# A change to a kernel

A Trainium2 kernel in raw Bass. Each change is traced through the code before it is run; then its result is given, and at the end why.

## The inputs

From the reference program:

~~~python
D_MODEL = 1024
BATCH = 1
SEQ = 256
DEPTH = 1
N_BRANCH = 4
BRANCH_W = D_MODEL // 2
DN_HEADS = 4
DN_DK = BRANCH_W // DN_HEADS
DN_DV = BRANCH_W // DN_HEADS
DN_CHUNK = 64
CONV_W = 4
GM_GROUPS = 4
GM_CH = BRANCH_W // GM_GROUPS
GM_CHUNK = 128
SW_HEADS = 8
SW_KV_HEADS = 2
SW_HD = BRANCH_W // SW_HEADS
SW_WINDOW = 128
SW_BLOCK = 128
MEM_LEN = 256
XM_HEADS = 4
XM_HD = BRANCH_W // XM_HEADS
EPS = 1e-6
NEG_INF = -1e30
IN_SPLITS = [
    3 * BRANCH_W,
    BRANCH_W,
    DN_HEADS,
    DN_HEADS,
    2 * BRANCH_W,
    BRANCH_W,
    SW_HEADS * SW_HD,
    SW_KV_HEADS * SW_HD,
    SW_KV_HEADS * SW_HD,
    BRANCH_W,
    XM_HEADS * XM_HD,
    BRANCH_W,
    N_BRANCH * D_MODEL,
]
D_IN = sum(IN_SPLITS)
DEPTH_2 = 2
N_MIXERS = 2
RMS_EPS = 1e-6
FFN_HIDDEN = 2816
Q_BLOCK = 128
NEG = -1e30
MLA_HEADS = 16
MLA_Q_LORA = 384
MLA_KV_LORA = 256
MLA_NOPE = 64
MLA_ROPE = 32
MLA_V = 64
ROPE_THETA = 10000.0
NSA_HEADS = 16
NSA_GROUPS = 4
NSA_QK = 64
NSA_V = 64
def setup_inputs(seed=0):
    out = dict(first_inputs(seed))
    for name, value in second_inputs(seed + 1).items():
        if name != "x":
            out[name + "_2"] = value
    return out
def setup_inputs(seed=0):
    import zlib
    import numpy as np
    out = dict(_drawn_inputs(seed))
    spreads = {}
    factors = {'norm_mem': 5.956,
     'sinks': 6.086,
     'ffn_norm_a_2': 8.0,
     'mix_norm_2': 8.0,
     'ffn_norm_b_2': 8.0,
     'final_norm_2': 32.648,
     'mla_q_norm_2': 8.0,
     'mla_kv_norm_2': 8.0,
     'nsa_cmp_pos_k_2': 22.44,
     'nsa_cmp_pos_v_2': 30.912,
     'rel_bias_2': 4.884}
    for name, (base, spread) in spreads.items():
        noise = np.random.default_rng([zlib.crc32(name.encode()), seed]).standard_normal(out[name].shape)
        drawn = base * np.exp(spread * noise) if base else spread * noise
        out[name] = __import__('jax').numpy.asarray(drawn.astype(out[name].dtype))
    for name, factor in factors.items():
        out[name] = (out[name] * factor).astype(out[name].dtype)
    return out
~~~

## The kernel

This version passes the check below. Parts that the changes do not touch are left out, as marked.

~~~python
import numpy as np
from contextlib import ExitStack
import concourse.bass as bass
from concourse import mybir
F32 = mybir.dt.float32
F32R = mybir.dt.float32r
ALU = mybir.AluOpType
ACT = mybir.ActivationFunctionType
AX = mybir.AxisListType
P = 128
S = 256
TT = S // P
D = 1024
# ... lines 14 to 22 left out
NBR = 4
# ... lines 24 to 36 left out
def plan():
# ... lines 38 to 41 left out
    t += ["ba"] + [f"dn{j}" for j in range(6)]
# ... lines 43 to 61 left out
NARROW_ONLY = {f"{n}{j}" for n in ("xmq", "swq", "gmu", "gmz") for j in range(2)} | {f"dn{j}" for j in range(6)} \
# ... lines 63 to 122 left out
def lay_out(a):
# ... lines 124 to 154 left out
    for j in range(6):
        put(f"dn{j}", cols(w_in, o_qkv + CW * j))
    for n in range(NBR):
# ... lines 158 to 168 left out
        for i in range(FT):
            put(f"f{f}g{i}", cols(g, CW * i))
            put(f"f{f}u{i}", cols(u, CW * i))
            put(f"f{f}d{i}", cols(d[CW * i:CW * (i + 1)], 0, D))
    put("mlain0", cols(win_m, 0))
    put("mlain1", cols(win_m, CW))
    rope = win_m[:, 640:672]
    last = np.concatenate([win_m[:, 512:640], np.zeros((D, 64), np.float32), rope, rope[:, 16:],
                           rope[:, :16]], axis=1)
    put("mlain2", cols(last, 0))
    q = wuq.reshape(MLA_QL, MLA_H, MLA_N + MLA_R)
    nope, rope = (np.ascontiguousarray(v).reshape(MLA_QL, -1) for v in (q[:, :, :MLA_N], q[:, :, MLA_N:]))
    put("uq0", cols(rope.reshape(MLA_QL, 4, 4, MLA_R).transpose(0, 2, 1, 3).reshape(MLA_QL, 512), 0, 512))
    for j in range(2):
        put(f"uq{j + 1}", cols(nope, 512 * j, 512))
    kv = wukv.reshape(MLA_KVL, MLA_H, 2, 64)
    put("uk", cols(np.ascontiguousarray(kv[:, :, 0]).reshape(MLA_KVL, D), 0, D))
    put("uv", cols(np.ascontiguousarray(kv[:, :, 1]).reshape(MLA_KVL, D), 0, D))
    for n, name in enumerate(("nkc", "nvc", "nks", "nvs", "nkw", "nvw")):
        put(name, cols(win_n, D + CW * n))
    put("ng", narrow(win_n, 2560, 3 * NSA_H))
    vec = np.zeros((P, NVEC), np.float32)
    for name, v in (("pre", a["norm_pre"][0]), ("mem", a["norm_mem"][0]), ("fa0", a["ffn_norm_a_2"][0]),
                    ("fa1", a["ffn_norm_a_2"][1]), ("mx0", a["mix_norm_2"][0]), ("mx1", a["mix_norm_2"][1]),
                    ("fb0", a["ffn_norm_b_2"][0]), ("fb1", a["ffn_norm_b_2"][1]),
                    ("qn", a["mla_q_norm_2"][0]), ("kvn", a["mla_kv_norm_2"][0]),
                    ("conv", a["conv_w"][0])):
        v = v.reshape(-1, P).T
        vec[:, VEC[name]:VEC[name] + v.shape[1]] = v
    row = np.zeros((P, NROW), np.float32)
    for name, v in (("onorm", a["dn_norm"][0]), ("gmn", a["gm_norm"][0]), ("bs", a["spatial_b"][0].reshape(-1)),
                    ("dtb", np.tile(a["dt_bias"][0], TT)), ("alog", np.tile(a["a_log"][0], TT)),
                    ("sink", a["sinks"][0])):
        row[:, ROW[name]:ROW[name] + v.shape[0]] = v[None, :]
    con, level, hot = constants()
    con[:, CON["gains"]:CON["gains"] + NVEC] = vec
    tok = lambda v: v[0].reshape(TT, P, D).transpose(1, 0, 2)
    blk = lambda w: w[0].reshape(CMP_L // 2, P, P).transpose(1, 0, 2).reshape(P, TW)
    pos = lambda p: p[0].reshape(CMP_L // 2, P).T
    tbl = np.full((BUCKETS + 1, NSA_H), NEG, np.float32)
    tbl[:BUCKETS] = a["rel_bias_2"]
    arrays = {
        "stream": stream, "x": tok(a["x"]), "mem": tok(a["mem"]),
        "first": np.concatenate([a["mem"][0].T.reshape(KC, P, S).transpose(1, 0, 2).reshape(P, 4, 2 * S),
                                 stream[0].reshape(P, 4, TW // 4)], axis=2), "row": row, "con": con,
        "level": level, "hot": hot,
        "spatial": a["spatial_w"][0].transpose(1, 0, 2), "bucket_bias": tbl,
        "post": np.broadcast_to(a["norm_post"][0], (P, D)),
        "final": np.broadcast_to(a["final_norm_2"], (P, D)),
        "w1": np.stack([blk(a["nsa_cmp_w1_k_2"]), blk(a["nsa_cmp_w1_v_2"])], axis=1),
        "w2": np.stack([a["nsa_cmp_w2_k_2"][0], a["nsa_cmp_w2_v_2"][0]], axis=1),
        "pos": np.stack([pos(a["nsa_cmp_pos_k_2"]), pos(a["nsa_cmp_pos_v_2"])], axis=1),
    }
    return {k: np.ascontiguousarray(v, dtype=np.float32) for k, v in arrays.items()}
def build(nc, A, out):
    ctx = ExitStack()
    with ctx:
        def sb(name, shape, dt=F32):
            return ctx.enter_context(nc.sbuf_tensor(name, shape, dt))
        def sem(name):
            return ctx.enter_context(nc.semaphore(name))
        raw = [sb(f"raw{i}", [P, TW]) for i in range(SLOTS)]
        high = [sb(f"high{i}", [P, TW + 32], F32R) for i in range(SLOTS)]
        low = [sb(f"low{i}", [P, TW + 32], F32R) for i in range(SLOTS)]
        x = sb("x", [P, TT, D])
        xs = sb("xs", [P, TT, D])
        nt = sb("nt", [P, 2, KC, S], F32R)
        nth, ntl = nt[:, 0], nt[:, 1]
        row = sb("row", [P, NROW])
        con = sb("con", [P, NCON])
        vec = con[:, CON["gains"]:CON["gains"] + NVEC]
        small = sb("small", [P, 960])
        SCR = 14336
        with nc.sbuf_tensor("scr_a", [P, 2048], F32), nc.sbuf_tensor("nt_y", [P, 2, KC, S], F32R) as nt_y, \
                nc.sbuf_tensor("scr_b", [P, 3072], F32), nc.sbuf_tensor("nt_m", [P, 2, KC, S], F32R) as nt_m:
            pass
        with nc.sbuf_tensor("scr_c", [P, 7456], F32), nc.sbuf_tensor("sw_keys", [P, 1024], F32R) as sw_keys, \
                nc.sbuf_tensor("sw_queries", [P, 2048], F32R) as sw_queries:
            pass
        with nc.sbuf_tensor("scr_d", [P, 2048], F32), nc.sbuf_tensor("ns_queries", [P, 4096], F32R) as ns_queries, \
# ... lines 249 to 257 stand in the diff
        hth = sb("hth", [P, 2, S], F32R)
        htl = sb("htl", [P, 2, S], F32R)
        sb("rest_of_line", [P, 8])
        late = sb("late", [P, 7168])
        ps = [ctx.enter_context(nc.psum_tensor(f"ps{i}", [P, 512], F32)) for i in range(4)]
        gate_ps = ctx.enter_context(nc.psum_tensor("ps4", [P, 1024], F32))
        up_ps = ctx.enter_context(nc.psum_tensor("ps6", [P, 1024], F32))
        ps += [b[:, 512 * i:512 * i + 512] for b in (gate_ps, up_ps) for i in range(2)]
        line = nc.dram_tensor("bias_by_distance", (NSA_H, 2 * S), F32).ap()
        def carve(memory, sizes, base=0):
            got, at = {}, base
            for name, size in sizes:
                got[name] = memory[:, at:at + size]
                at += size
            assert at <= memory.shape[1], (at, sizes)
            return got
        def c_(name, w):
            return con[:, CON[name]:CON[name] + w]
        ident, upto, ones = (c_(n, P) for n in ("ident", "upto", "ones"))
        causal, window = c_("causal", 256), c_("window", 256)
        used_small = [0]
        def tiny(w):
            used_small[0] += w
            assert used_small[0] <= 960
            return small[:, used_small[0] - w:used_small[0]]
        def r3(ap, a):
            return ap.rearrange("p (a b) -> p a b", a=a)
        def vcol(name, c):
            return vec[:, VEC[name] + c:VEC[name] + c + 1]
        def rowof(name, w):
            return row[:, ROW[name]:ROW[name] + w]
        at_buf = carve(scr, [("s", 1024), ("p", 1024)])
        at_s = [at_buf["s"][:, 0:512], at_buf["s"][:, 512:1024], xs[:, 0, 0:512]]
        at_p = [at_buf["p"][:, 512 * i:512 * i + 512] for i in range(2)]
        xm = carve(scr, [("k", 1024), ("v", 1040), ("q", 1024), ("z", 1024), ("y", 1024)], 2048)
        sw = carve(scr, [("v", 272), ("k", 1024), ("q", 2048), ("z", 1024), ("y", 1024)], 7184)
        gm = carve(scr, [("u", 1024), ("z", 1024), ("v", 1024), ("w", 512), ("wt", 512), ("sq", 1024)], 2048)
        dn = carve(scr, [("cin", 3120), ("cact", 3072), ("tok", 3072), ("kb", 1024), ("rw", 512),
                         ("kt", 1024), ("qt", 1024), ("qgt", 512), ("kd", 512)])
        mg = carve(scr, [("sg", 2048), ("prod", 2048), ("m", 2048), ("o", 2048), ("post", 1024)])
        ff = carve(scr, [("sg", 512), ("h", 512), ("g", 512), ("u", 512)])
        ml = carve(scr, [("buf", 2048), ("q", 4096), ("k", 4096), ("y", 2048), ("v1", 1040)])
        mlc = carve(late, [("rot", 512), ("kr", 512)], 1280)
# ... lines 301 to 308 stand in the diff
        nl["xv"] = nl["y"][:, 0:1280]
        ns.update(carve(nl["w1"], [("kw", 2048), ("vs", 528), ("vw", 528), ("new", 512)]))
        nt_ = carve(late, [("hot", 512), ("tbl", 16)], 2304)
        nt_["line"] = nt_["hot"]
        sems = {}
        def s_(name):
            if name not in sems:
                sems[name] = ctx.enter_context(nc.semaphore(name))
            return sems[name]
        raw_here = [s_(f"raw_here{i}") for i in range(SLOTS)]
        w_high, w_low, w_used = s_("w_high"), s_("w_low"), s_("w_used")
        bank_done = [s_("bank_done0"), s_("bank_done1")]
        def val(base, i):
            return base if i is None else i[0] * i[1] + base
        def by(i, step):
            return None if i is None else (i, step)
        def high_of(t, c=slice(0, TW)):
            at = 32 * ((t % SLOTS + (PLAN[t] in NARROW_ONLY)) % 2)
            return high[t % SLOTS][:, at + c.start:at + c.stop]
        def low_of(t, c=slice(0, TW)):
            at = 32 * ((SLOTS + t % SLOTS + (PLAN[t] in NARROW_ONLY or PLAN[t] in GATE_AND_UP)) % 2)
            return low[t % SLOTS][:, at + c.start:at + c.stop]
        def few_columns(tile):
            chunks = tile[:, 0:KC * P].rearrange("p (k w) -> p k w", k=KC)
            return chunks[:, :, 0:P // 2], chunks[:, :, P // 2:P]
        def split_high(act, t, i=None):
            act.wait_ge(raw_here[t % SLOTS], val(16 * (t // SLOTS + 1), by(i, 16)))
            if t >= SLOTS:
                act.wait_ge(w_used, val(t - SLOTS + 1, by(i, SLOTS)))
            if i is None and PLAN[t] == "ng":
                nc.scalar.activation(few_columns(high_of(t))[0], few_columns(raw[t % SLOTS])[0], ACT.Copy).then_inc(w_high, 1)
                return
            n = TW if i is not None else USED.get(PLAN[t], TW)
            nc.scalar.activation(high_of(t, slice(0, n)), raw[t % SLOTS][:, 0:n], ACT.Copy).then_inc(w_high, 1)
        def split_low(dve, t, i=None):
            dve.wait_ge(w_high, val(t + 1, by(i, SLOTS)))
            if i is None and PLAN[t] == "ng":
                rounded, rest = few_columns(high_of(t))
                nc.vector.tensor_tensor(rest, few_columns(raw[t % SLOTS])[0], rounded.bitcast(F32),
                                        ALU.subtract).then_inc(w_low, 1)
                return
            n = TW if i is not None else USED.get(PLAN[t], TW)
            nc.vector.tensor_tensor(low_of(t, slice(0, n)), raw[t % SLOTS][:, 0:n],
                                    high_of(t, slice(0, n)).bitcast(F32), ALU.subtract).then_inc(w_low, 1)
        def split_low_half(dve, t, half):
            if half == 0:
                dve.wait_ge(w_high, t + 1)
            c = slice(TW // 2 * half, TW // 2 * half + TW // 2)
            ins = nc.vector.tensor_tensor(low_of(t, c), raw[t % SLOTS][:, c], high_of(t, c).bitcast(F32),
                                          ALU.subtract)
            if half:
                ins.then_inc(w_low, 1)
        def plain_free(name):
            return UNIT[name] // 2
        def bank_of(name):
            return 4 + UNIT[name] % 2
        class Chain:
            def __init__(self, eng, name):
                self.eng, self.sem, self.n = eng, s_(name), 0
            def mark(self, ins):
                ins.then_inc(self.sem, 1)
                self.n += 1
            def link(self, ins):
                self.mark(ins)
                self.eng.wait_ge(self.sem, self.n)
            def join(self):
                self.eng.wait_ge(self.sem, self.n)
        as3 = lambda ap, n: ap.rearrange("p (t c) -> p t c", t=n)
        NTM, NTY = (nt_m[:, 0], nt_m[:, 1]), (nt_y[:, 0], nt_y[:, 1])
        TURNS = {
            "pre": (xs, 8, "pre", nth, ntl),
            "ym": (as3(xm["y"], TT), 4, None, yth[:, 0], ytl[:, 0]),
            "yc": (as3(sw["y"], TT), 4, None, yth[:, 2], ytl[:, 2]),
            "ya": (as3(dn["kt"], TT), 4, None, yth[:, 3], ytl[:, 3]),
            "merged": (as3(mg["m"], TT), 8, None) + NTM,
            "mly": (as3(ml["y"], TT), 8, None) + NTY,
            "nsy": (as3(nl["y"], TT), 8, None) + NTY,
        }
        turn_at, n_ = {}, 0
        for name, spec in TURNS.items():
# ... lines 389 to 449 left out
        opening = r3(late[:, 0:KC * S + TW], PARTS)
# ... lines 451 to 619 left out
        def pe_plain(pe, name, kind, after=None, acts=NT_):
# ... lines 621 to 813 left out
        def pe_units(pe, first, n, lead, ready, fill=None, y=None):
# ... lines 815 to 891 left out
        def act_units(act, first, n, lead, sinks=False, y=None, splits=(), behind={}):
# ... lines 893 to 965 left out
        def dve_units(dve, ch, first, n, evac, lead, sinks=False, y=None, weigh=None, splits=()):
# ... lines 967 to 1031 left out
        d_bat = dn["kb"][0:2 * DN_H, 0:S]
        n_gt = ns["gt"][0:3 * NSA_H]
        cin = dn["cin"][:, 0:3108].rearrange("p (c t) -> p c t", c=12)
        cact = dn["cact"].rearrange("p (c t) -> p c t", c=12)
        tok = dn["tok"].rearrange("p (t c d) -> p t c d", t=TT, c=12)
        d_T, d_TT, d_P = (dn["cin"][:, 1024 * n:1024 * n + 1024] for n in range(3))
        d_E, d_Es, d_Lm = (dn["cact"][:, 1024 * n:1024 * n + 1024] for n in range(3))
        d_L, d_A = dn["kb"], dn["qt"]
        d_Lms = [d_Lm, d_Es]
        d_u, d_wt, d_S, d_vn = (dn["cact"][:, a:b] for a, b in ((0, 1024), (1024, 1536), (1536, 2048),
                                                              (2048, 2560)))
        d_qg = dn["cin"][:, 2048:2560]
        d_kbt = xs[:, 0, :]
        d_level = xs[:, 1, 0:LEVELS * P].rearrange("p (l i) -> p l i", l=LEVELS)
        d_sz = late[:, 6144:7168]
# ... lines 1047 to 1050 left out
        (dn_conv, dn_act, dn_turn, dn_tok, dn_sum, dn_ready, dn_fm, dn_fa, dn_fd, dn_absz,
         dn_exps, dn_g, dn_gcs, dn_gcd, dn_egs, dn_diff, dn_ed, dn_kk, dn_la, dn_lm, dn_p, dn_pc, dn_y,
         dn_t, dn_u, dn_uc, dn_wc, dn_o0, dn_sc, dn_vnd, dn_osum, dn_out,
         dn_level, dn_tap0, dn_bas, dn_back, dn_side, dn_gcr) = (
            s_("dn_" + n) for n in ("conv", "act", "turn", "tok", "sum", "ready", "fm", "fa", "fd",
# ... lines 1056 to 1061 left out
        kn_ = lambda t: [tok[:, t, 4 + h, :] for h in range(DN_H)]
        qn_ = lambda t: [tok[:, t, h, :] for h in range(DN_H)]
        DN_TURNS = [
            (kn_(0), dn["kt"][:, 0:512], 0), (kn_(1), dn["kt"][:, 512:1024], 1),
            (qn_(0), dn["qt"][:, 0:512], 2), (qn_(1), dn["qt"][:, 512:1024], 3),
            ([pair(dn["kb"], h) for h in range(4)], d_kbt[:, 0:512], FREE),
            ([pair(dn["kb"], 4 + h) for h in range(4)], d_kbt[:, 512:1024], 7),
            ([pair(d_qg, h) for h in range(4)], dn["qgt"], 0),
# ... lines 1070 to 1324 left out
                gate_norm(n0 + 2, i)
                split_low(dve, tb + 8, i)
                up_sum(n0 + 2, i)
                hidden(n0 + 2, i)
                split_low(dve, tb + 9, i)
                rest(n0 + 2, i)
            te, ne = tb + 3 * FT - 4, n0 + FT - 1
            split_low(dve, te + 2)
            gate_sum(ne)
            gate_norm(ne)
            split_low(dve, te + 3)
            up_sum(ne)
            hidden(ne)
            dve.wait_ge(ff_hhigh, ne + 1)
            nc.vector.tensor_tensor(htl_last, r3(ff["h"], 2), hth_last.bitcast(F32), ALU.subtract).then_inc(ff_hlow, 1)
            split_low(dve, te + 4)
            for q in range(3):
                update(q)
                if follow and q == 1:
                    split_low_half(dve, tb + 3 * FT + 1, 0)
                if q in tail:
                    tail[q]()
            if follow:
                dve_late_turn(dve, follow, range(0, 2))
            update(3)
            if follow:
                dve_late_turn(dve, follow, range(2, 4))
                split_low_half(dve, tb + 3 * FT + 1, 1)
                dve_late_turn(dve, follow, range(4, KC))
            if not follow and tb + 3 * FT + 1 < NT:
                split_low(dve, tb + 3 * FT + 1)
        mg_sig, mg_mul, mg_add, mg_post = (s_("mg_" + n) for n in ("sig", "mul", "add", "post"))
        MB = TILE[f"gate{BRANCH[1]}00"] - 6
        OUT_BANKS = (4, 5, 6, 7)
        def merged_turned(half, t):
            return turn_at["merged"] + 2 * half + t + 1
        def pe_merged_turn(pe, half, t):
            pe.wait_ge(mg_add, 4 * (NBR - 2) + 2 * half + t + 1)
            if half:
                pe.wait_ge(turn_low, merged_turned(0, t))
            for c in range(4):
                last = nc.tensor.transpose(pair(ps[2 + t], c), pair(mg["m"], 8 * half + 4 * t + c), ident)
            last.then_inc(turned, 1)
        def act_merged(act, half, t):
            act.wait_ge(turned, merged_turned(half, t))
            nc.scalar.activation(NTM[0][:, 4 * half:4 * half + 4, P * t:P * t + P], r3(ps[2 + t], 4), ACT.Copy)\
                .then_inc(turn_high, 1)
        def dve_merged(dve, half, t):
            to = (slice(None), slice(4 * half, 4 * half + 4), slice(P * t, P * t + P))
            dve.wait_ge(turn_high, merged_turned(half, t))
            nc.vector.tensor_tensor(NTM[1][to], r3(ps[2 + t], 4), NTM[0][to].bitcast(F32), ALU.subtract)\
                .then_inc(turn_low, 1)
        def pe_out(pe, j, t):
            w, k0 = slot(TILE[f"out{j}"], 4, 512), 4 * (j % 2)
            weights_here(pe, TILE[f"out{j}"])
            if j < 2:
                pe.wait_ge(turn_low, merged_turned(j, t))
            for k in range(4):
                last = split_product(ps[OUT_BANKS[2 * (j // 2) + t]][:, :], [a[:, k0 + k, P * t:P * t + P] for a in NTM],
                                     [v[:, k, :] for v in w], k0 + k == 0, k0 + k == KC - 1)
            return last
        def half_contraction(out_, t, g, tt):
            w = slot(t, 4, 512)
            for k in range(4):
                last = split_product(out_, [a[:, 4 * g + k, P * tt:P * tt + P] for a in NT_], [v[:, k, :] for v in w],
                                     g + k == 0, g == 1 and k == 3)
            return last
        def pe_merge_gates(pe, n, half):
            for g in range(2):
                t = MB + 6 * n + 3 * half + g
                weights_here(pe, t)
                for tt in range(TT):
                    if g == 0:
                        pe.wait_ge(mg_sig, 4 * n + 2 * half + tt - 1)
                    last = half_contraction(ps[4 + tt][:, :], t, g, tt)
                last.then_inc(w_used, 1)
        def pe_merge_up(pe, n, half):
            t = MB + 6 * n + 3 * half + 2
            weights_here(pe, t)
            for tt in range(TT):
                pe.wait_ge(mg_mul, 4 * n + 2 * half + tt - 1)
                last = by_token(ps[tt][:, :], slot(t, 4, 512), 0, 512, (yth[:, n], ytl[:, n]), 4, tt)
            last.then_inc(w_used, 1)
        first = [late[:, 2048:3072], dn["tok"][:, 0:1024]]
        def pe_first_gate(pe, half, g):
            t = TILE[FIRST[half][g]]
            weights_here(pe, t)
            for tt, b in enumerate(FIRST_GATE_BANKS):
                last = half_contraction(ps[b][:, :], t, g, tt)
            last.then_inc(w_used, 1)
        def pe_first_up(pe, half, tt):
            t = TILE[FIRST_UP[half]]
            weights_here(pe, t)
            last = by_token(ps[FIRST_UP_BANKS[half][tt]][:, :], slot(t, 4, 512), 0, 512, (yth[:, 0], ytl[:, 0]), 4, tt)
            if tt:
                last.then_inc(w_used, 1)
        def act_first_gates(act, half):
            act.wait_ge(w_used, TILE[FIRST[half][1]] + 1)
            for tt, b in enumerate(FIRST_GATE_BANKS):
                nc.scalar.activation(first[half][:, 512 * tt:512 * tt + 512], ps[b][:, :], ACT.Sigmoid)\
                    .then_inc(mg_sig, 1)
        def dve_first_up(dve, half):
            dve.wait_ge(w_used, TILE[FIRST_UP[half]] + 1)
            for tt, b in enumerate(FIRST_UP_BANKS[half]):
                dve.wait_ge(mg_sig, 2 * half + tt + 1)
                c = slice(512 * tt, 512 * tt + 512)
                nc.vector.tensor_tensor(first[half][:, c], ps[b][:, :], first[half][:, c], ALU.mult)\
                    .then_inc(mg_mul, 1)
        def act_merge_half(act, n, half, turned_before=False):
            t = MB + 6 * n + 3 * half
            split_high(act, t + 2)
            split_high(act, t + 3)
            act.wait_ge(w_used, t + 2)
            for tt in range(TT):
                act.wait_ge(mg_mul, 4 * (n - 1) + 2 * half + tt + 1)
                c = slice(1024 * half + 512 * tt, 1024 * half + 512 * tt + 512)
                nc.scalar.activation(mg["sg"][:, c], ps[4 + tt][:, :], ACT.Sigmoid).then_inc(mg_sig, 1)
            if turned_before:
                for tt in range(TT):
                    act_merged(act, 0, tt)
            split_high(act, t + 4)
        def dve_merge_half(dve, n, half, turned_before=False):
            t = MB + 6 * n + 3 * half
            split_low(dve, t + 2)
            split_low(dve, t + 3)
            if turned_before:
                for tt in range(TT):
                    dve_merged(dve, 0, tt)
            split_low(dve, t + 4)
            dve.wait_ge(w_used, t + 3)
            for tt in range(TT):
                q = 4 * n + 2 * half + tt
                c = slice(1024 * half + 512 * tt, 1024 * half + 512 * tt + 512)
                dve.wait_ge(mg_sig, q + 1)
                if n > 1:
                    dve.wait_ge(mg_add, 4 * (n - 2) + 2 * half + tt + 1)
                nc.vector.tensor_tensor(mg["prod"][:, c], ps[tt][:, :], mg["sg"][:, c], ALU.mult).then_inc(mg_mul, 1)
                dve.wait_ge(mg_mul, q + 1)
                old = mg["m"][:, c] if n > 1 else first[half][:, 512 * tt:512 * tt + 512]
                nc.vector.tensor_tensor(mg["m"][:, c], old, mg["prod"][:, c], ALU.add).then_inc(mg_add, 1)
        (ml_chigh, ml_sum, ml_ms, ml_rs, ml_spread, ml_rows, ml_kvm, ml_kvhigh, ml_kvlow, ml_kr,
         ml_krd, ml_qrd, ml_q, ml_qa, ml_qd, ml_ka, ml_kd, ml_va, ml_vd, ml_v) = (
            s_("ml_" + n) for n in ("chigh", "sum", "ms", "rs", "spread", "rows", "kvm", "kvhigh",
                                    "kvlow", "kr", "krd", "qrd", "q", "qa", "qd", "ka", "kd", "va", "vd", "v"))
        def uq_here(eng, j, b):
            if b:
                eng.wait_ge(w_used, TILE[f"uq{j}"] + 1)
            else:
                eng.wait_ge(ml_q, j + 1)
        def uk_here(eng, b):
            if b == 3:
                eng.wait_ge(w_used, TILE["uk"] + 1)
            else:
                eng.wait_ge(ml_q, 3 + b + 1)
        m_e, m_ms, m_rs = tiny(TT), tiny(4), tiny(4)
        m_sq, m_kv, m_kvn = r3(mlb["sq"], 5), r3(mls["kv"], 2), r3(mls["kvn"], 2)
        m_rows = mlb["rows"]
        MLA_SCALE = (MLA_N + MLA_R) ** -0.5
        mq, mk_ = r3(ml["q"], MLA_H), r3(ml["k"], MLA_H)
        mrot = r3(mlc["rot"], 2)
        cos_, sin_ = c_("cos", S), c_("sin", S)
        (ns_w1, ns_tbl, ns_line, ns_linec, ns_lined, ns_bias, ns_hid, ns_kc, ns_cmpd, ns_vc,
         ns_cs, ns_cm, ns_ce, ns_posed, ns_ct, ns_ctc, ns_co, ns_cy, ns_pos, ns_gt, ns_gate) = (
            s_("ns_" + n) for n in ("w1", "tbl", "line", "linec", "lined", "bias", "hid", "kc",
                                    "cmpd", "vc", "cs", "cm", "ce", "posed", "ct", "ctc", "co", "cy",
                                    "pos", "gt", "gate"))
        n_gate = tiny(TT * 48)
# ... lines 1492 to 1650 left out
        def _(act):
# ... lines 1652 to 1750 left out
            nc.scalar.activation(yth[:, 1], r3(gm["sq"], 4), ACT.Copy).then_inc(gm_high, 1)
# ... lines 1752 to 1755 left out
            for j in range(6):
                name = f"dn{j}"
# ... lines 1758 to 1778 left out
            for c in range(2 * DN_H):
                last = nc.scalar.activation(dn["cin"][:, 1024 + P * c:1024 + P * c + P], tok[:, 1, c, :], ACT.Square,
# ... lines 1781 to 1860 left out
            for j in range(3):
# ... lines 1862 to 1864 left out
                for c in (2 * j, 2 * j + 1):
                    src = bank[:, S * (c % 2):S * (c % 2) + S]
                    if c < 3:
                        nc.scalar.activation(ch_[:, c, :], src, ACT.Copy, scale=vcol("qn", c))
# ... lines 1869 to 1876 left out
            for j in (1, 2):
                if j == 2:
                    act.wait_ge(ml_kvm, 1)
                    nc.scalar.activation(ch_[:, 3:5, :], m_kvn, ACT.Copy).then_inc(ml_kvhigh, 1)
# ... lines 1881 to 1969 left out
        def _(dve):
# ... lines 1971 to 2071 left out
            nc.vector.tensor_tensor(ytl[:, 1], r3(gm["sq"], 4), yth[:, 1].bitcast(F32), ALU.subtract)\
# ... lines 2073 to 2075 left out
            for j in range(6):
                name = f"dn{j}"
# ... lines 2078 to 2104 left out
            for j in range(6):
                dve.wait_ge(dn_turn, j + 1)
                nc.vector.tensor_copy(tok[:, :, 2 * j:2 * j + 2, :],
# ... lines 2108 to 2112 left out
            sqb = dn["cin"][:, 0:2048].rearrange("p (t c d) -> p t c d", t=TT, c=2 * DN_H)
            ch.link(nc.vector.tensor_tensor(sqb[:, 0], tok[:, 0, 0:8, :], tok[:, 0, 0:8, :], ALU.mult))
# ... lines 2115 to 2125 left out
            for t in range(TT):
                ch.mark(nc.vector.tensor_tensor(tok[:, t, 0:8, :], tok[:, t, 0:8, :], bc(d_rs[:, 8 * t:8 * t + 8], P),
                                                ALU.mult))
            ch.join()
            kb = heads(dn["kb"])
            for t in range(TT):
                ch.mark(nc.vector.tensor_tensor(kb[:, t], tok[:, t, 4:8, :], bc(d_beta[:, 4 * t:4 * t + 4], P),
# ... lines 2133 to 2135 left out
            nc.vector.tensor_tensor(r3(dn["rw"], 4), kb[:, 1], bc(d_egc[:, 4:8], P), ALU.mult)
            nc.vector.tensor_tensor(r3(dn["kd"], 4), tok[:, 0, 4:8, :], bc(d_ekd[:, 0:4], P), ALU.mult)
            nc.vector.tensor_tensor(r3(d_qg, 4), tok[:, 1, 0:4, :], bc(d_egc[:, 4:8], P), ALU.mult)\
# ... lines 2139 to 2175 left out
            for l in range(1, LEVELS):
                if 2 < l + 1 < LEVELS - 1:
                    mask_level(l + 1)
                if l == 2:
                    for t in range(TT):
                        ch.mark(nc.vector.tensor_tensor(tok[:, t, 8:12, :], tok[:, t, 8:12, :],
# ... lines 2182 to 2208 left out
            o = dn["kt"]
# ... lines 2210 to 2256 left out
            for j in range(2):
# ... lines 2258 to 2260 left out
                for c in range(2 * j, min(2 * j + 2, 3)):
                    src = ps[bank_of(name)][:, S * (c % 2):S * (c % 2) + S]
                    last = nc.vector.scalar_tensor_tensor(out=cl_[:, c, :], in0=src, scalar=vcol("qn", c),
                                                          in1=ch_[:, c, :].bitcast(F32), op0=ALU.mult,
# ... lines 2265 to 2293 left out
            for j in (1, 2):
                if j == 2:
# ... lines 2296 to 2300 left out
                    nc.vector.tensor_tensor(cl_[:, 3:5, :], m_kvn, ch_[:, 3:5, :].bitcast(F32), ALU.subtract)\
# ... lines 2302 to 2468 left out
        def _(pe):
# ... lines 2470 to 2577 left out
            for j in range(6):
                pe_plain(pe, f"dn{j}", "F")
# ... lines 2580 to 2623 left out
            for rhs, first_pair, bank, from_act, from_dve in ((dn["qt"], 0, 3, 2, 2), (d_kbt, 0, 1, 3, 2),
                                                              (d_kbt, 4, 2, 3, 3), (dn["qt"], 4, FREE, 3, 3)):
                pe.wait_ge(dn_fa, from_act)
                pe.wait_ge(dn_fd, from_dve)
                for n in range(first_pair, first_pair + 4):
                    last = nc.tensor.matmul(pair(ps[bank], n % 4), pair(dn["kt"], n), pair(rhs, n),
# ... lines 2630 to 2710 left out
            for n in range(PAIRS):
                last = nc.tensor.matmul(pair(ps[n // 4], n % 4), pair(d_TT, n), tok[:, n // 4, 8 + n % 4, :],
                                        start=True, stop=True)
            last.then_inc(dn_u, 1)
            for h in range(DN_H):
                last = nc.tensor.matmul(pair(ps[2], h), pair(dn["rw"], h), pair(d_TT, 4 + h), start=True, stop=True)
# ... lines 2717 to 2723 left out
            for h in range(DN_H):
                last = nc.tensor.matmul(pair(ps[6], h), pair(dn["kd"], h), pair(d_u, h), start=True, stop=True)
# ... lines 2726 to 2734 left out
            for h in range(DN_H):
                nc.tensor.matmul(pair(ps[0], h), pair(dn["qgt"], h), pair(d_S, h), start=True, stop=False,
# ... lines 2737 to 2759 left out
            pe.wait_ge(mg_sig, 4 * NBR)
# ... lines 2761 to 2766 left out
            pe.wait_ge(mg_mul, 4 * NBR)
# ... lines 2768 to 2786 left out
            C_ = (ch_, cl_)
# ... lines 2788 to 2949 left out
~~~

## The check

Each version is built for the chip and then run in the instruction-level simulator with its race detector on. The run must end, and the outputs must be finite and agree with the reference within bounds. A version can fail by a data race, a semaphore race, a deadlock, NaN or inf, wrong values, a read of memory that it has not written, or a refusal by the build. The simulator fills memory that was never written with NaN and refuses most reads of bytes that still belong to an earlier tile.

## Change 1, to the kernel above

~~~diff
--- before.py
+++ after.py
@@ -249,9 +249,10 @@
                 nc.sbuf_tensor("ns_keys", [P, 2048], F32R) as ns_keys:
             pass
         scr = sb("scr", [P, SCR])
-        with nc.sbuf_tensor("half_line", [P, 8], F32), \
-                nc.sbuf_tensor("yth", [P, NBR, 4, S], F32R) as yth, \
-                nc.sbuf_tensor("ytl", [P, NBR, 4, S], F32R) as ytl:
+        with nc.sbuf_tensor("yth", [P, NBR, 4, S], F32R) as yth, nc.sbuf_tensor("ytl", [P, NBR, 4, S], F32R) as ytl:
+            pass
+        with nc.sbuf_tensor("before_latents", [P, 1032], F32), nc.sbuf_tensor("latents_high", [P, 5, S], F32R) as ch_, \
+                nc.sbuf_tensor("between_latents", [P, 1792], F32), nc.sbuf_tensor("latents_low", [P, 5, S], F32R) as cl_:
             pass
         with nc.sbuf_tensor("before_late", [P, 1032], F32), nc.sbuf_tensor("ns_window", [P, 2048], F32R) as ns_window:
             pass
@@ -301,8 +302,6 @@
         ml_turned = [r3(ml["y"][:, 1024 * n:1024 * n + 1024], 4) for n in range(2)]
         mls = carve(late, [("kv", 512), ("kvn", 512), ("diag", 512), ("v0", 1040)], 4352)
         mlb = carve(scr, [("sq", 1280), ("rows", 512)])
-        ch_ = yth.rearrange("p n k s -> p (n k) s")[:, 4:9]
-        cl_ = ytl.rearrange("p n k s -> p (n k) s")[:, 0:5]
         ns = carve(scr, [("q", 2048), ("qs", 4096), ("ks", 2048), ("bias", 4096), ("xk", 1280),
                          ("gt", 256)])
         nl = carve(late, [("w1", 4096), ("y", 2048), ("vc", 1024)])
~~~

### Trace

1. The hunks.
 - Hunk 1 drops the 8-element `half_line` before the `yth`/`ytl` overlay, so both names start 32 bytes earlier. It also adds an overlay naming `ch_` and `cl_` after pads of 1032 and 1792 elements.
 - Hunk 2 removes the old `ch_`/`cl_`, which were slices of `yth` and `ytl`.
 - No semaphore, PSUM bank, loop or shape changes.

2. Base arithmetic, in fp32 elements per partition. Let B be the end of `scr`. The `with ...: pass` blocks free their space, so `hth` then takes B..B+512, `htl` B+512..B+1024, `rest_of_line` B+1024..B+1032, and `late` B+1032..B+8200. Total allocation is unchanged. The new overlay ends at B+1032+1280+1792+1280 = B+5384, inside the range that `late` covers, so space is no concern.

3. Do the latents move? The old `ch_` was rows 4:9 of `yth` at B+8, giving B+8+1024 = B+1032, which is `late[0:1280]`. The new one starts at B+1032. The old `cl_` was rows 0:5 of `ytl` at B+4104. The new one starts at B+1032+1280+1792 = B+4104, `late[3072:4352]`. It ends where `mls` begins (4352), and `mlc` begins at 1280. The shape [P, 5, S] and F32R dtype match uses such as `ch_[:, 3:5, :]`. The latents keep their exact bytes.

4. Where do the branch outputs move? In `late` coordinates:
 - `yth` was -1024..3072 and is now -1032..3064. Its quarters start at -1032, -8, 1016 and 2040.
 - `ytl` was 3072..7168 and is now 3064..7160. Its quarters are 3064..4088, 4088..5112, 5112..6136 and 6136..7160.
 - Fp32 alignment holds, since a shift of 32 bytes is a multiple of 4.

5. Low end: `yth[:, 0]` now occupies B..B+1024, exactly `hth` plus `htl`, and does not reach back into `scr`. `yth[:, 1]` takes `rest_of_line` and `late[0:1016]`. The printed code gives `rest_of_line` no handle, so nothing there can clash.

6. High end: `d_sz = late[:, 6144:7168]` formerly coincided with `ytl[:, 3]`. The new quarter is 6136..7160. `ytl[:, 2]` stops at 6136, short of `d_sz`. Only the fourth quarter still meets it, as it did before, and its extra columns 6136..6144 come from the former end of `ytl[:, 2]`, now moved down. No new pair arises.

7. Middle: `first = [late[:, 2048:3072], dn["tok"][:, 0:1024]]`. Formerly `late[2048:3072]` was exactly `yth[:, 3]`, whose "ya" contents come last. Now `yth[:, 3]` covers 2040..3064, and columns 3064..3072 belong to `ytl[:, 0]`: k = 0, tokens 0 to 7. Is `ytl[:, 0]` live while `first[0]` is in use?

8. `pe_first_up` passes `(yth[:, 0], ytl[:, 0])` to `by_token`, for tt = 0 and 1 and for both halves. `act_first_gates(0)` writes, at tt = 1, `first[0][:, 512:1024]`, which is `late[2560:3072]` and includes those 8 columns. `dve_first_up(0)` rewrites them with the product at tt = 1. The low parts of ym for tokens 0..7 in chunk 0 are overwritten by sigmoids and then by products. `pe_first_up(1, 0)` multiplies tokens 0..127 and still needs them, while the half-0 result must be kept for `dve_merge_half` with n = 1. The overlap in lifetime is real.

9. Is there an order? `act_first_gates(0)` waits only for `w_used` of the second gate tile. The printed body of `pe_first_up` waits only through `weights_here`, with no `mg_sig` or `mg_mul`. After the gates PE can therefore read `ytl[:, 0]` while ScalarE writes columns 3064..3072. Then `dve_first_up(0)` waits `w_used` of the half-0 up tile and `mg_sig`, while PE's half-1 product has no printed wait on `mg_mul`. The engines are separate instruction streams synchronised only by semaphores, as the Trainium skill's architecture overview states.

10. Could weight traffic order them? `weights_here` and the call sites are left out. If the up tile's split came after the sigmoids on ScalarE's queue, the half-0 pair might be ordered. The half-1 pair would need a similar accident on VectorE. Even with both ordered, the half-1 read would take overwritten low parts. A pass is not left open by either route.

11. Weighing: latents and space are sound. The fault is the 8-element overlap of `first[0]` with live `ytl[:, 0]`. The buffers were disjoint before, so no wait was needed between them and none is printed. The likely first report is a data race between PE reading `ytl[:, 0]` and ScalarE or VectorE writing `first[0]`.

Verdict before the run: it fails with a data race (chance of passing: 4 in 100).

### Result

The version failed with a data race.

~~~text
RaceCondition: Single-core race (core 0)
READ(ytl) without proper synchronization with prior op WRITE(late) which is Activation instruction #173, but this READ is only synchronized with Activation instructions through #163.
Prior Instruction I-680 : ACT Activation out=[dt.float32@late_set+2560:[[7168, 128], [1, 512]]] in=[dt.float32@ps6_set:[[1024, 128], [1, 512]], 0, 1, 0] func=ActivationFunctionType.Sigmoid  update:S[mg_sig]++1
Current Instruction I-5196 :  PE Matmult out=[dt.float32@ps6_set+512:[[1024, 128], [1, 512]]] in=[dt.float32r@high1_set+32:[[2080, 128], [1, 512]], dt.float32r@ytl_set:[[4096, 128], [1, 128]]] start_tensor_calc=False stop_tensor_calc=False tile_size=(128, 128) tile_position=(0, 0) 
~~~

## Trying a fix

Steps 7 to 9 found it: the WRITE, `late` 2560 to 3072, is `act_first_gates(0)` at tt = 1; the READ is `ytl[:, 0]`, chunk 0, tokens 0 to 127, at `late` 3064. A repair must move `first[0]` down 8 columns, onto `yth[:, 3]`.

~~~diff
--- before.py
+++ after.py
@@ -1405,5 +1405,5 @@
                 last = by_token(ps[tt][:, :], slot(t, 4, 512), 0, 512, (yth[:, n], ytl[:, n]), 4, tt)
             last.then_inc(w_used, 1)
-        first = [late[:, 2048:3072], dn["tok"][:, 0:1024]]
+        first = [late[:, 2040:3064], dn["tok"][:, 0:1024]]
         def pe_first_gate(pe, half, g):
             t = TILE[FIRST[half][g]]
~~~

`first[0]` again covers exactly `yth[:, 3]`, columns 2040 to 3064: it begins where `yth[:, 2]` ends and stops where `ytl[:, 0]` begins, with the same width of 1024 and no new space. `half_line` stays dropped and the latents stay put. The remaining risk is a left-out use of `late` placed by the old quarter bounds, which would meet a shifted quarter and show as a second race or wrong values. Chance of passing: 82 in 100.

The patched version passed the check.

The pass confirms that the overlap was the failing fault and that no further fault of the shifted quarters shows in the check; it was not run on a chip. The patch cures the fault and gives up nothing of the change. "A repair must move `first[0]`" is too narrow: putting `half_line` back would also part the buffers. `d_sz` keeps its place, and no printed line calls for moving it. The patched `first[0]` still shares its bytes with `yth[:, 3]`, as it did before the change; the order that keeps those two uses apart stands in left-out lines, and only the passing runs bear it out.

## Why change 1 failed

The rule that decides the case: two engines that touch the same bytes, at least one of them writing, need an order between them, and the printed `pe_first_up` has no wait on `mg_sig` or `mg_mul`. The unordered access comes from the message, the overlap from the code.

Before the change no wait was needed, because `first[0]` was exactly `yth[:, 3]` and ended where `ytl[:, 0]` began.

A chip can be harmed (not run): engines synchronize only through semaphores, as the Trainium skill's architecture page says. Sigmoids or products can replace the low parts of tokens 0 to 7 before a product reads them.

The trace in hindsight. Steps 7 to 9 decided it: the 8 shared columns, the Activation write to `late[2560:3072]`, and the missing wait in `pe_first_up`.

The message settles the doubt of step 10 for the Activation pair it names: the read is synchronized only through #163, not #173. It does not say which half the product belongs to, since the up banks and tile order are left out. It says nothing of the later VectorE write.

Step 7's claim that the "ya" contents "come last" and the orders weighed in step 10 rested on left-out call sites. "A pass is not left open by either route" was firmer than the printed code allows: an order that put every read of those columns before the writes would have left the values intact. The patched version has no such overlap, so wrong values from it cannot arise there either.

To carry over. When an overlay is moved by even a few elements, recompute every hand-written slice of the memory beneath it, such as `late[:, 2048:3072]`. An end that no longer meets its old quarter is not a fault in itself, as `d_sz` shows. Check which new bytes the slice now shares, whether they are live, and what orders the engines that use them.
